# A change to a kernel

A Trainium2 kernel in Tile. Each change is traced through the code before it is run; then its result is given, and at the end why.

## The inputs

From the reference program:

~~~python
D_MODEL = 1024
BATCH = 1
SEQ = 256
DEPTH = 1
GRID_W = 64
CTX_LEN = 256
HEAD_DIM = 64
ATTN_HEADS = 8
ATTN_KV_HEADS = 2
GQA_GROUP = ATTN_HEADS // ATTN_KV_HEADS
RET_HEADS = 8
ATTN_WIDTH = ATTN_HEADS * HEAD_DIM
KV_WIDTH = ATTN_KV_HEADS * HEAD_DIM
RET_WIDTH = RET_HEADS * HEAD_DIM
MIX_WIDTH = ATTN_WIDTH + RET_WIDTH
IN_PROJ_WIDTH = ATTN_WIDTH + 2 * KV_WIDTH + 4 * RET_WIDTH
SPLITS = (ATTN_WIDTH, ATTN_WIDTH + KV_WIDTH, ATTN_WIDTH + 2 * KV_WIDTH,
          ATTN_WIDTH + 2 * KV_WIDTH + RET_WIDTH, ATTN_WIDTH + 2 * KV_WIDTH + 2 * RET_WIDTH,
          ATTN_WIDTH + 2 * KV_WIDTH + 3 * RET_WIDTH)
FFN_HIDDEN = -(-8 * D_MODEL // (3 * 256)) * 256
N_MOD = 6
QBLOCK = 128
RET_CHUNK = 128
ROPE_BASE = 10000.0
ATTN_SCALE = HEAD_DIM ** -0.5
EPS = 1e-6
D_MIX = D_MODEL
HGRN_W = D_MIX // 2
CONV_W = D_MIX - HGRN_W
HGRN_HEADS = 4
HGRN_DV = HGRN_W // HGRN_HEADS
HGRN_DK = 128
HGRN_F = HGRN_HEADS * HGRN_DK
CONV_GROUPS = 8
CONV_K = 3
CHUNK = 64
def setup_inputs(seed=0):
    out = dict(first_inputs(seed))
    for name, value in second_inputs(seed + 1).items():
        if name != "x":
            out[name + "_2"] = value
    return out
def setup_inputs(seed=0):
    import zlib
    import numpy as np
    out = dict(_drawn_inputs(seed))
    spreads = {}
    factors = {'g_post_mix': 2.733,
     'g_post_ffn': 2.841,
     'q_norm_g': 8.0,
     'k_norm_g': 8.0,
     'ffn1_norm_2': 5.902,
     'mix_norm_2': 2.919,
     'lb_param_2': 8.0,
     'hgrn_out_norm_2': 8.0,
     'xattn_norm_2': 8.0,
     'mem_norm_2': 8.0,
     'ffn2_norm_2': 24.046,
     'final_norm_2': 8.085}
    for name, (base, spread) in spreads.items():
        noise = np.random.default_rng([zlib.crc32(name.encode()), seed]).standard_normal(out[name].shape)
        drawn = base * np.exp(spread * noise) if base else spread * noise
        out[name] = __import__('jax').numpy.asarray(drawn.astype(out[name].dtype))
    for name, factor in factors.items():
        out[name] = (out[name] * factor).astype(out[name].dtype)
    return out
~~~

## The kernel

This version passes the check below. Parts that the changes do not touch are left out, as marked.

~~~python
from contextlib import ExitStack
import numpy as np
import concourse.bass as bass
import concourse.tile as tile
from concourse import mybir
from concourse._compat import with_exitstack
F32 = mybir.dt.float32
F32R = mybir.dt.float32r
U32 = mybir.dt.uint32
I32 = mybir.dt.int32
ACTF = mybir.ActivationFunctionType
ALU = mybir.AluOpType
AXX = mybir.AxisListType.X
P = 128
D = 1024
KT = D // P
FF = 2816
NCH = FF // 256
EPS = 1e-6
RING = 8
RAWS = 4
LOOK = 3
AHEAD = 3
COLS = {}
_n = 0
for _name, _w in (("b_mod", 48), ("g_pre_mix", 8), ("g_pre_ffn", 8), ("ffn1_norm_2", 8), ("mix_norm_2", 8),
                  ("xattn_norm_2", 8), ("mem_norm_2", 8), ("ffn2_norm_2", 8), ("c", 8), ("c_ctx", 8),
                  ("lb_param_2", 8), ("conv_w_2", 12)):
    COLS[_name] = _n
    _n += _w
NCOL = _n
ROWS = {}
_n = 0
# ... lines 34 to 38 left out
NROW = _n
K_ID = 0
K_COS = 128
K_SIN = K_COS + 128
K_POS = K_SIN + 128
NKEEP = K_POS + 8
NDIFF = 4 * P
NMASK = 7 * 128
NCONST = NKEEP + NDIFF + NMASK
# ... lines 48 to 73 left out
class Costed:
    def __init__(self, pe):
        self.pe = pe
        self.spent = 0.0
    def matmul(self, out, lhsT, rhs, start, stop):
        n = 1
        for d in rhs.shape[1:]:
            n *= d
        self.spent += n / 2400.0 * (1 if rhs.dtype == F32R else 4) + 0.003
        self.pe.matmul(out=out, lhsT=lhsT, rhs=rhs, start=start, stop=stop)
    def transpose(self, out, in_, ident):
        self.spent += 0.11
        self.pe.transpose(out, in_, ident)
@with_exitstack
def blocks_kernel(ctx: ExitStack, tc: tile.TileContext, a, out):
# ... lines 89 to 93 left out
    const = ctx.enter_context(tc.tile_pool(name="const", bufs=1))
    wp = ctx.enter_context(tc.tile_pool(name="wp", bufs=1))
    sp = ctx.enter_context(tc.tile_pool(name="sp", bufs=1))
    ps = ctx.enter_context(tc.tile_pool(name="ps", bufs=1, space=bass.MemoryType.PSUM))
    serial = [0]
    def nm(base):
        serial[0] += 1
        return f"{base}{serial[0]}"
    def k4(shape=(P, D), dt=F32):
        return sp.tile(list(shape), dt, tag="k4", bufs=7, name=nm("k4_"))
    def kr(shape=(P, D), dt=F32):
        return sp.tile(list(shape), dt, tag="row", bufs=2, name=nm("row_"))
    def km(shape=(P, D), dt=F32):
        return sp.tile(list(shape), dt, tag="macc", bufs=2, name=nm("macc_"))
    def k2(shape=(P, 512), dt=F32):
        return sp.tile(list(shape), dt, tag="k2", bufs=12, name=nm("k2_"))
    def k1(shape=(P, 256), dt=F32):
        return sp.tile(list(shape), dt, tag="k1", bufs=4, name=nm("k1_"))
    def kh(shape=(P, 2, P), dt=F32R):
        return sp.tile(list(shape), dt, tag="kh", bufs=6, name=nm("kh_"))
    def sm(n):
        return sp.tile([P, n], F32, tag="sm", bufs=32, name=nm("sm_"), padded_shape=[P, 16])
    def pmm(shape=(P, 512)):
        return ps.tile(list(shape), F32, tag="mm", bufs=2, name=nm("mm_"))
    def ptp(shape=(P, 4, P)):
        return ps.tile(list(shape), F32, tag="tp", bufs=2, name=nm("tp_"))
    def pacc(shape=(P, 512)):
        return ps.tile(list(shape), F32, tag="acc", bufs=4, name=nm("acc_"))
    keep = const.tile([P, NKEEP], F32, name="keep")
    cols = const.tile([P, NCOL], F32, name="cols")
    small = const.tile([P, 144], F32, name="small")
    ident = keep[:, K_ID:K_ID + P]
    x_res = {t: const.tile([P, D], F32, name=f"x_{t}") for t in "AB"}
    ktm = const.tile([P, 8, 256], F32, name="ktm")
    vm = const.tile([P, 2, D], F32, name="vm")
    ones = const.tile([P, P], F32, name="ones")
    def col(name, j):
        o = COLS[name] + j
        return cols[:, o:o + 1]
    def row_src(name):
        o, w = ROWS[name]
        return a["rows"][o:o + w].partition_broadcast(P)
    order = []
    at = {"dma": 0, "use": 0, "cur": -1, "raw": 0, "live": 0, "look": LOOK}
    class Unit:
        def __init__(self, shape, parts, uses, kind="split"):
            self.shape, self.parts, self.uses, self.kind = shape, parts, uses, kind
            self.ok = False
            self.index = len(order)
            order.append(self)
        def load(self):
            if self.parts is None:
                return
            raw = wp.tile([P, 1024], F32, tag="raw", bufs=RAWS, name=nm("raw_"))
            self.raw = raw.rearrange("p (a b) -> p a b", a=self.shape[0])
            for c0, c1, src in self.parts:
                nc.sync.dma_start(out=self.raw[:, :, c0:c1], in_=src)
        def prepare(self):
            if self.kind == "split":
                hi = wp.tile([P, 1024], F32R, tag="hi", bufs=RING, name=nm("hi_"))
                lo = wp.tile([P, 1024], F32R, tag="lo", bufs=RING, name=nm("lo_"))
                self.hi, self.lo = (z.rearrange("p (a b) -> p a b", a=self.shape[0]) for z in (hi, lo))
                act(out=self.hi, in_=self.raw, func=ACTF.Copy)
                dve.tensor_tensor(out=self.lo, in0=self.raw, in1=self.hi, op=ALU.subtract)
            elif self.kind != "plain":
                self.kind(self)
            self.ok = True
        def get(self):
            assert self.ok
            at["cur"] = max(at["cur"], self.index)
            self.uses -= 1
            if self.uses == 0:
                if self.kind == "split":
                    at["live"] -= 1
                else:
                    at["raw"] -= 1
            return (self.hi, self.lo) if self.kind == "split" else self.raw
    def prefetch():
        while True:
            moved = False
            if at["dma"] < len(order) and (order[at["dma"]].parts is None or at["raw"] < RAWS):
                u = order[at["dma"]]
                u.load()
                at["raw"] += u.parts is not None
                at["dma"] += 1
                moved = True
            if at["use"] < at["dma"] and at["use"] <= at["cur"] + at["look"]:
                u = order[at["use"]]
                if u.kind != "split" or at["live"] < RING:
                    u.prepare()
                    if u.kind == "split":
                        at["live"] += 1
                    if u.kind != "plain" and u.parts is not None:
                        at["raw"] -= 1
                    if u.kind not in ("plain", "split"):
                        at["cur"] = max(at["cur"], u.index) if at["cur"] == u.index - 1 else at["cur"]
                        skipped.add(u.index)
                    at["use"] += 1
                    moved = True
            while at["cur"] + 1 in skipped:
                at["cur"] += 1
            if not moved:
                return
    skipped = set()
    def w_unit(w, r0, kt, c0, width, uses, kind="split"):
        src = w[r0:r0 + kt * P, c0:c0 + width].rearrange("(k p) c -> p k c", p=P)
        return Unit((kt, width), [(0, width, src)], uses, kind)
    clock = [0.0]
    def drive(*gens):
        threads = [[g, 0.0, None] for g in gens]
        idle = 0
        while threads:
            prefetch()
            can = [th for th in threads if th[1] <= clock[0] + 1e-6 and (th[2] is None or th[2].ok)]
            strict = [th for th in can if th[2] is None or th[2].index <= at["cur"]
                      or at["use"] > min(th[2].index + AHEAD, len(order) - 1)]
            can = strict or can
            if can:
                th = can[0]
            else:
                later = [th[1] for th in threads if th[2] is None or th[2].ok]
                assert later, "every thread waits for a unit"
                clock[0] = max(clock[0], min(later))
                continue
            before = pe.spent
            try:
                delay, need = next(th[0])
            except StopIteration:
                threads.remove(th)
                continue
            finally:
                clock[0] += pe.spent - before
            idle = 0 if pe.spent > before else idle + 1
            at["look"] = LOOK + idle // 12
            assert idle < 20000, ("no thread goes on", at, [(th[0].__name__, th[0].gi_frame.f_lineno,
                                  th[2] and (th[2].index, th[2].ok)) for th in threads])
            th[1], th[2] = clock[0] + delay, need
    def until(cond):
        while not cond():
            yield 0.2, None
    def mm3(o, lh, ll, rh, rl, start, stop):
        pe.matmul(out=o, lhsT=lh, rhs=rh, start=start, stop=False)
        pe.matmul(out=o, lhsT=lh, rhs=rl, start=False, stop=False)
        pe.matmul(out=o, lhsT=ll, rhs=rh, start=False, stop=stop)
    def rstd_of(ss, width, n=1):
        v, u, q = sm(n), sm(n), sm(n)
        dve.tensor_scalar(out=v, in0=ss, scalar1=1.0 / width, scalar2=EPS, op0=ALU.mult, op1=ALU.add)
        dve.tensor_scalar(out=u.bitcast(I32), in0=v.bitcast(I32), scalar1=-0.5, scalar2=float(0x5F3759DF),
                          op0=ALU.mult, op1=ALU.add)
        for beta in (3.0, 12.0, 768.0):
            if n == 1:
                dve.scalar_tensor_tensor(out=q, in0=u, scalar=u, in1=v, op0=ALU.mult, op1=ALU.mult)
            else:
                dve.tensor_tensor(out=q, in0=u, in1=u, op=ALU.mult)
                dve.tensor_tensor(out=q, in0=q, in1=v, op=ALU.mult)
            dve.scalar_tensor_tensor(out=u, in0=q, scalar=beta, in1=u, op0=ALU.subtract, op1=ALU.mult)
        dve.tensor_scalar(out=u, in0=u, scalar1=-1.0 / 8192, scalar2=None, op0=ALU.mult)
        return u
    def square_sum(x):
        junk = k4()
        ss = sm(1)
        act(out=junk, in_=x, func=ACTF.Square, accum_out=ss)
        return ss
    def rms(x):
        return rstd_of(square_sum(x), D)
    def t_bank(src, b, m=4):
        t = ptp()
        for j in range(m):
            pe.transpose(t[:, j, :], src[:, (b + j) * P:(b + j + 1) * P], ident)
        return t
    def split_cols(hi, lo, gname, t, b):
        for j in range(4):
            act(out=hi[:, b + j, :], in_=t[:, j, :], func=ACTF.Copy, scale=col(gname, b + j))
        for j in range(4):
            dve.scalar_tensor_tensor(out=lo[:, b + j, :], in0=t[:, j, :], scalar=col(gname, b + j),
                                     in1=hi[:, b + j, :], op0=ALU.mult, op1=ALU.subtract)
    def split_plain(hi, lo, t, b, m=4):
        act(out=hi[:, b:b + m, :], in_=t[:, 0:m, :], func=ACTF.Copy)
        dve.tensor_tensor(out=lo[:, b:b + m, :], in0=t[:, 0:m, :], in1=hi[:, b:b + m, :], op=ALU.subtract)
    def xt_pair():
        return k4((P, 8, P), F32R), k4((P, 8, P), F32R)
    def xj_pair(dt=F32R):
        return tuple(sp.tile([P, 8, 256], dt, tag=f"xj{i}", bufs=1, name=nm(f"xj{i}_")) for i in range(2))
    def bc3(v, n, w):
        return v.unsqueeze(2).to_broadcast([P, n, w])
    def flat(v):
        return v.rearrange("p a b -> p (a b)")
    w_mod, w_in, w_out, wkv = a["w_mod"][0], a["w_in"][0], a["w_out"][0], a["w_kv_mem_2"][0]
    w_in2 = a["w_in_2"][0]
    accs = {}
    done = set()
    x_in = {}
    def mod_unit(j, kt):
        def consume(u):
            for c in ((0, 1) if j < 2 else (0,)):
                s = csil[:, 8 * c + kt:8 * c + kt + 1]
                if kt == 0:
                    accs[j, c] = km()
                    dve.tensor_scalar(out=accs[j, c], in0=u.raw[:, 0, :], scalar1=s, scalar2=None, op0=ALU.mult)
                else:
                    dve.scalar_tensor_tensor(out=accs[j, c], in0=u.raw[:, 0, :], scalar=s, in1=accs[j, c],
                                             op0=ALU.mult, op1=ALU.add)
            if kt == 7:
                done.add(("sum", j))
        Unit((1, D), [(0, D, w_mod[kt * P:(kt + 1) * P, j * D:(j + 1) * D])], 1, consume)
    def load_x(t):
        def consume(u):
            i = "ABCD".index(t)
            src = a["x"] if t in "AB" else a["ctx"]
            x_in[t] = x_res[t] if t in "AB" else k4()
            nc.sync.dma_start(out=x_in[t], in_=src[0, (i % 2) * P:(i % 2 + 1) * P, :])
        Unit(None, None, 1, consume)
    mods = [(j, kt) for j in range(6) for kt in range(8)]
    def some_mod(n=1):
        for _ in range(n):
            if mods:
                mod_unit(*mods.pop(0))
    u_vm, u_km = [], []
    for kt in range(8):
        u_vm.append(w_unit(wkv, kt * P, 1, D, D, 1, "plain"))
        some_mod()
    for j in range(8):
        u_km.append(w_unit(wkv, 0, 8, j * P, P, 1))
        some_mod()
        if j % 2 == 1:
            load_x("CDAB"[j // 2])
    def group(c0, uses):
        g = []
        for i in range(4):
            g.append(w_unit(w_in, 256 * i, 2, c0, 512, uses))
            some_mod()
        return g
    u_kv = [w_unit(w_in, 512 * i, 4, 512, 256, 4) for i in range(2)]
    u_qa, u_kr, u_vr, u_qr, u_gr = group(0, 2), group(1280, 4), group(1792, 4), group(768, 2), group(2304, 2)
    def units8(w, rows=range(8), mod=False):
        g = []
        for i in rows:
            g.append(w_unit(w, P * i, 1, 0, D, 2))
            if mod and len(mods) > 8:
                some_mod()
        return g
    def ffn_units(parts_in, w_down):
        gu, dn = [], [None] * NCH
        def down(c):
            dn[c] = [w_unit(w_down, 256 * c + P * k, 1, 0, D, 2) for k in range(2)]
        for c in range(NCH):
            quad = []
            for i in range(4):
                r = slice(256 * i, 256 * (i + 1))
                parts = []
                for q, (w, off) in enumerate(parts_in):
                    src = w[r, off + 256 * c:off + 256 * (c + 1)].rearrange("(k p) c -> p k c", p=P)
                    parts.append((256 * q, 256 * (q + 1), src))
                quad.append(Unit((2, 512), parts, 2))
            gu.append(quad)
            some_mod()
            if c > 0:
                down(c - 1)
        down(NCH - 1)
        return gu, dn
    def units2(c0):
        return [[w_unit(w_in2, 0, 8, c0 + 256 * i + P * b, P, 1) for b in range(2)] for i in range(2)]
    u_out = units8(w_out, mod=True)
    f0 = ffn_units([(a["w_ffn_in"][0], 0), (a["w_ffn_in"][0], FF)], a["w_ffn_out"][0])
    f1 = ffn_units([(a["ffn1_gate_2"][0], 0), (a["ffn1_up_2"][0], 0)], a["ffn1_down_2"][0])
    u_zi = [w_unit(w_in2, 256 * i, 2, 1024, 512, 2) for i in range(4)]
    u_zg = [w_unit(w_in2, 256 * i, 2, 1536, 512, 2) for i in range(4)]
    u_zf, u_zq, u_zc, u_zu, u_zb = units2(512), units2(0), units2(2560), units2(3072), units2(2048)
    u_out2 = units8(a["w_out_2"][0], (4, 5, 6, 7, 0, 1, 2, 3))
# ... lines 363 to 365 left out
    nc.scalar.dma_start(out=cols, in_=a["cols"])
    mem_t = [k4() for _ in range(2)]
    for i in range(2):
        nc.sync.dma_start(out=mem_t[i], in_=a["mem_2"][0, i * P:(i + 1) * P, :])
    nc.scalar.dma_start(out=keep, in_=a["consts"][:, 0:NKEEP])
    o0 = ROWS["q_norm_g"][0]
    nc.scalar.dma_start(out=small, in_=a["rows"][o0:o0 + 144].partition_broadcast(P))
    pool.memset(ones, 1.0)
    csil = const.tile([P, 16], F32, name="csil")
    act(out=csil, in_=cols[:, COLS["c"]:COLS["c"] + 16], func=ACTF.Silu)
    modc = const.tile([P, 6, 2, 8], F32, name="modc")
    xt, xsT = {}, {}
    mh, ml = xj_pair()
    m32, mem_ss = [], sm(2)
    for i in range(2):
        m = k4((P, 8, P))
        m32.append(m)
        for b in (0, 4):
            t = t_bank(mem_t[i], b)
            for j in range(4):
                g = col("mem_norm_2", b + j)
                if j < 2:
                    act(out=m[:, b + j, :], in_=t[:, j, :], func=ACTF.Copy, scale=g)
                else:
                    dve.tensor_scalar(out=m[:, b + j, :], in0=t[:, j, :], scalar1=g, scalar2=None, op0=ALU.mult)
    for i in range(2):
        act(out=k4(), in_=mem_t[i], func=ACTF.Square, accum_out=mem_ss[:, i:i + 1])
        c = slice(i * P, (i + 1) * P)
        act(out=mh[:, :, c], in_=m32[i], func=ACTF.Copy)
        dve.tensor_tensor(out=ml[:, :, c], in0=m32[i], in1=mh[:, :, c], op=ALU.subtract)
    mem_r = rstd_of(mem_ss, D, 2)
    def memory():
        acc = [[pacc() for _ in range(2)] for _ in range(2)]
        for kt in range(8):
            yield 0, u_vm[kt]
            w = u_vm[kt].get()
            for i in range(2):
                for h in range(2):
                    s = slice(h * 512, (h + 1) * 512)
                    pe.matmul(out=acc[i][h], lhsT=m32[i][:, kt, :], rhs=w[:, 0, s], start=(kt == 0), stop=(kt == 7))
        rows = k1((P, 2, P))
        for i in range(2):
            for h in range(2):
                act(out=vm[:, i, h * 512:(h + 1) * 512], in_=acc[i][h], func=ACTF.Copy, scale=mem_r[:, i:i + 1])
            pool.tensor_scalar(out=rows[:, i, :], in0=ident, scalar1=mem_r[:, i:i + 1], scalar2=None, op0=ALU.mult)
        yield 0, u_km[0]
        t = ptp((P, 256))
        pe.matmul(out=t, lhsT=ones, rhs=flat(rows), start=True, stop=True)
        rbc = k1()
        act(out=rbc, in_=t, func=ACTF.Copy)
        for j in range(8):
            yield 0, u_km[j]
            hi, lo = u_km[j].get()
            if j % 2 == 0:
                t = pmm((P, 2, 256))
            for k in range(8):
                mm3(t[:, j % 2, :], hi[:, k, :], lo[:, k, :], mh[:, k, :], ml[:, k, :], k == 0, k == 7)
            if j % 2 == 1:
                dve.tensor_tensor(out=ktm[:, j - 1:j + 1, :], in0=t, in1=rbc.unsqueeze(1).to_broadcast([P, 2, 256]),
                                  op=ALU.mult)
        done.add("memory")
    def inputs():
        for t in "CDAB":
            yield from until(lambda: t in x_in)
            ss = square_sum(x_in[t])
            yield 0, None
            r = rstd_of(ss, D)
            xs = k4()
            act(out=xs, in_=x_in[t], func=ACTF.Copy, scale=r)
            yield 4, None
            y = k4((P, 8, P))
            for b in (0, 4):
                tb = t_bank(xs, b)
                act(out=y[:, b:b + 4, :], in_=tb, func=ACTF.Copy)
                yield 0.5, None
            xsT[t] = y
    def mod_cols(j):
        for c in ((0, 1) if j < 2 else (0,)):
            acc = accs.pop((j, c))
            t = ptp((P, 8))
            for k in range(8):
                pe.matmul(out=t[:, k:k + 1], lhsT=acc[:, k * P:(k + 1) * P], rhs=ones[:, 0:1], start=True, stop=True)
            b = cols[:, COLS["b_mod"] + 8 * j:COLS["b_mod"] + 8 * j + 8]
            dve.tensor_tensor(out=modc[:, j, c, :], in0=t, in1=b, op=ALU.add)
    def mod_scale(j, gname):
        for c in ((0, 1) if j < 2 else (0,)):
            g = cols[:, COLS[gname]:COLS[gname] + 8]
            dve.scalar_tensor_tensor(out=modc[:, j, c, :], in0=modc[:, j, c, :], scalar=1.0, in1=g,
                                     op0=ALU.add, op1=ALU.mult)
    gtg = {}
    def mod_row(j, name, bname, gname):
        acc = accs.pop((j, 0))
        b = km()
        nc.scalar.dma_start(out=b, in_=row_src(bname))
        g = kr()
        nc.scalar.dma_start(out=g, in_=row_src(gname))
        yield 2.5, None
        for h in range(2):
            s = slice(h * 512, (h + 1) * 512)
            t = ptp((P, 512))
            pe.matmul(out=t, lhsT=ones, rhs=acc[:, s], start=True, stop=True)
            dve.tensor_tensor(out=b[:, s], in0=t, in1=b[:, s], op=ALU.add)
            dve.tensor_tensor(out=g[:, s], in0=g[:, s], in1=b[:, s], op=ALU.mult)
            yield 0, None
        gtg[name] = g
    def modulation():
        for j in range(6):
            yield from until(lambda: ("sum", j) in done)
            if j == 2:
                yield from mod_row(2, "m", "b_gt_m", "g_post_mix")
# ... lines 476 to 483 left out
    mod_thread = modulation()
    def modulated(hi, lo, src, j, c, b):
        y = k2((P, 4, P))
        for i in range(4):
            s1, s2 = modc[:, j + 1, c, b + i:b + i + 1], modc[:, j, c, b + i:b + i + 1]
            dve.tensor_scalar(out=y[:, i, :], in0=src[:, i, :], scalar1=s1, scalar2=s2, op0=ALU.mult, op1=ALU.add)
        act(out=hi[:, b:b + 4, :], in_=y, func=ACTF.Copy)
        dve.tensor_tensor(out=lo[:, b:b + 4, :], in0=y, in1=hi[:, b:b + 4, :], op=ALU.subtract)
    lg = const.tile([P, 16], F32, name="lg")
    dec = const.tile([P, 8, 8], F32, name="dec")
    rope = const.tile([P, 3, 2, 2, 64], F32, name="rope")
    lb = const.tile([P, 3, 4], F32, name="lb")
    def small_tables():
# ... lines 497 to 525 left out
        dve.tensor_scalar(out=lb[:, 1, :], in0=lb[:, 0, :], scalar1=-1.0, scalar2=1.0, op0=ALU.mult, op1=ALU.add)
    def tables(kind, i):
        if kind == "r":
            return keep[:, K_COS + 64 * i:K_COS + 64 * i + 64], keep[:, K_SIN + 64 * i:K_SIN + 64 * i + 64]
        return rope[:, kind, i, 0, :], rope[:, kind, i, 1, :]
    def do_rope(dst, src, n, kind, i):
        t1, t2 = tables(kind, i)
        tmp = k2((P, n, 64))
        def bc(t, w):
            return t.unsqueeze(1).to_broadcast([P, n, w])
        dve.tensor_tensor(out=dst, in0=src, in1=bc(t1, 64), op=ALU.mult)
        dve.tensor_tensor(out=tmp[:, :, 0:32], in0=src[:, :, 32:64], in1=bc(t2[:, 0:32], 32), op=ALU.mult)
        dve.tensor_tensor(out=tmp[:, :, 32:64], in0=src[:, :, 0:32], in1=bc(t2[:, 32:64], 32), op=ALU.mult)
        dve.tensor_tensor(out=dst, in0=dst, in1=tmp, op=ALU.add)
    def head_squares(ss, src, n, width):
        sq = k2((P, n, width))
        act(out=sq, in_=src, func=ACTF.Square)
        dve.tensor_reduce(out=ss, in_=sq, axis=AXX, op=ALU.add)
    st = {}
    def proj(t, units, width, delay=0):
        o = pacc((P, width))
        kt = 0
        for u in units:
            yield delay, u
            delay = 0
            hi, lo = u.get()
            for k in range(u.shape[0]):
                mm3(o, xt[t][0][:, kt, :], xt[t][1][:, kt, :], hi[:, k, :], lo[:, k, :], kt == 0, kt == 7)
                kt += 1
        st["o"] = o
    def v3(o):
        return o.rearrange("p (n d) -> p n d", d=64)
    key_tile = {"C": 0, "D": 1, "A": 2, "B": 3}
    qT, vr, gr, kfb, att_o, att_l, attT, retT = {}, {}, {}, {}, {}, {}, {}, {}
    def projections():
# ... lines 561 to 622 left out
        for i, t in enumerate("CDAB"):
# ... lines 624 to 626 left out
            if t in "CD":
                tb = t_bank(flat(kk["AB"[i]]), 0)
                act(out=krT[:, :, i * P:(i + 1) * P], in_=tb, func=ACTF.Copy)
        qq = {}
        for i, t in enumerate("AB"):
            yield from proj(t, u_qr, 512)
            qq[t] = k2((P, 8, 64))
            do_rope(qq[t], v3(st["o"]), 8, "r", i)
        o = pacc((P, 8, 64))
        for h in range(8):
            for i, t in enumerate("CD"):
                pe.matmul(out=o[:, h, :], lhsT=flat(kfb[t][:, h]), rhs=vr[t][:, h, :], start=(i == 0), stop=(i == 1))
        st["state"] = state = k2((P, 8, 64))
        act(out=state, in_=o, func=ACTF.Copy)
        st["qq"] = qq
        done.add("qr")
        for i, t in enumerate("AB"):
            yield from proj(t, u_gr, 512)
            gr[t] = k2((P, 8, 64))
            act(out=flat(gr[t]), in_=st["o"], func=ACTF.Silu)
        done.add("gr")
    def attention(t):
        yield from until(lambda: "q" in done)
        kT, va = st["kT"], st["va"]
        att_o[t] = pacc((P, 8, 64))
        att_l[t] = sm(8)
        for h in range(8):
            g, j = divmod(h, 4)
            s = pmm()
            sl = slice(64 * g, 64 * g + 64)
            pe.matmul(out=s, lhsT=qT[t][sl, j, :], rhs=flat(kT[sl]), start=True, stop=True)
            m = sm(1)
            dve.tensor_reduce(out=m, in_=s, axis=AXX, op=ALU.max)
            dve.tensor_scalar(out=m, in0=m, scalar1=-0.125, scalar2=None, op0=ALU.mult)
            p = k2()
            act(out=p, in_=s, func=ACTF.Exp, scale=0.125, bias=m, accum_out=att_l[t][:, h:h + 1])
            yield 2.4, None
            tb = t_bank(p, 0)
            pT = k2((P, 4, P))
            act(out=pT, in_=tb, func=ACTF.Copy)
            yield 1.0, None
            for i in range(4):
                pe.matmul(out=att_o[t][:, h, :], lhsT=pT[:, i, :], rhs=va[:, i, 64 * g:64 * g + 64],
                          start=(i == 0), stop=(i == 3))
        r = sm(8)
        dve.reciprocal(out=r, in_=att_l[t])
        y = k2((P, 8, 64))
        dve.tensor_tensor(out=y, in0=att_o[t], in1=bc3(r, 8, 64), op=ALU.mult)
        yield 1.5, None
        attT[t] = (k2((P, 4, P), F32R), k2((P, 4, P), F32R))
        split_plain(*attT[t], t_bank(flat(y), 0), 0)
        done.add(("att", t))
    def retention():
        yield from until(lambda: "qr" in done)
        qq, state, krT = st["qq"], st["state"], st["krT"]
        dist = k2((P, 4, P))
        nc.scalar.dma_start(out=dist, in_=a["consts"][:, NKEEP:NKEEP + NDIFF].rearrange("p (a b) -> p a b", a=4))
        j0, j1 = xj_pair(F32)
        qrT = j1[:, 0:4, :]
        qf = j1[:, 4:8, :].rearrange("p a (e b d) -> p (a e) b d", b=2, d=64)
        qfT = {}
        for i, t in enumerate("AB"):
            yield 1, None
            act(out=qrT[:, :, i * P:(i + 1) * P], in_=t_bank(flat(qq[t]), 0), func=ACTF.Copy)
            for b in range(2):
                dve.tensor_tensor(out=qf[:, :, b, :], in0=qq[t], in1=bc3(dec[:, 2 * b + i, :], 8, 64), op=ALU.mult)
            yield 1.5, None
            qfT[t] = j0[:, 4 * i:4 * i + 4, :].rearrange("p a (b c) -> p (a b) c", b=2)
            for b in (0, 4):
                act(out=qfT[t][:, b:b + 4, :], in_=t_bank(qf.rearrange("p n b d -> p (n b d)"), b), func=ACTF.Copy)
                yield 0.5, None
        yield from until(lambda: ("att", "A") in done and ("att", "B") in done and "gr" in done)
        ret_o = {t: pacc((P, 8, 64)) for t in "AB"}
        def decays(h):
            e1, e2, off = k1((P, P)), k1((P, P)), k1((P, 2, P))
            f, b = lg[:, h:h + 1], lg[:, 8 + h:9 + h]
            act(out=e1, in_=dist[:, 0, :], func=ACTF.Exp, scale=f)
            act(out=e2, in_=dist[:, 1, :], func=ACTF.Exp, scale=b)
            act(out=off[:, 0, :], in_=dist[:, 2, :], func=ACTF.Exp, scale=f)
            act(out=off[:, 1, :], in_=dist[:, 3, :], func=ACTF.Exp, scale=b)
            dve.tensor_tensor(out=e1, in0=e1, in1=e2, op=ALU.mult)
            dve.tensor_tensor(out=e1, in0=e1, in1=ident, op=ALU.add)
            return e1, off
# ... lines 710 to 723 left out
        for h in range(8):
# ... lines 725 to 728 left out
            wh = w.pop(h)
            for i, t in enumerate("AB"):
                o = ret_o[t][:, h, :]
                pe.matmul(out=o, lhsT=qfT[t][:, h, :], rhs=state[:, h, :], start=True, stop=False)
                for k, u in enumerate("AB"):
                    pe.matmul(out=o, lhsT=wh[:, 2 * k + i, :], rhs=vr[u][:, h, :], start=False, stop=(k == 1))
        mu, ss, y = sm(16), sm(16), {}
        for i, t in enumerate("AB"):
            m = mu[:, 8 * i:8 * i + 8]
            dve.tensor_reduce(out=m, in_=ret_o[t], axis=AXX, op=ALU.add)
            dve.tensor_scalar(out=m, in0=m, scalar1=1.0 / 64, scalar2=None, op0=ALU.mult)
            y[t] = k2((P, 8, 64))
            dve.tensor_tensor(out=y[t], in0=ret_o[t], in1=bc3(m, 8, 64), op=ALU.subtract)
            head_squares(ss[:, 8 * i:8 * i + 8], y[t], 8, 64)
            dve.tensor_tensor(out=y[t], in0=y[t], in1=gr[t], op=ALU.mult)
        done.add("ret_o")
        r = rstd_of(ss, 64, 16)
        for i, t in enumerate("AB"):
            dve.tensor_tensor(out=y[t], in0=y[t], in1=bc3(r[:, 8 * i:8 * i + 8], 8, 64), op=ALU.mult)
        yield 6, None
        for t in "AB":
            hl = (k2((P, 4, P), F32R), k2((P, 4, P), F32R))
            split_plain(*hl, t_bank(flat(y[t]), 0), 0)
            retT[t] = hl
            yield 0, None
    def lin8(units, parts, acc, delay=0, wait=None):
        for kt, u in enumerate(units):
            if kt == 4 and wait:
                yield from until(wait)
                delay = 1.0
            yield delay, u
            delay = 0
            hi, lo = u.get()
            lh, ll = parts(kt)
            for h in range(2):
                s = slice(h * 512, (h + 1) * 512)
                mm3(acc[h], lh, ll, hi[:, 0, s], lo[:, 0, s], kt == 0, kt == 7)
    def post(t, acc, gate):
        ss = sm(2)
        for h in range(2):
            act(out=k2(), in_=acc[h], func=ACTF.Square, accum_out=ss[:, h:h + 1])
        s1 = sm(1)
        dve.tensor_tensor(out=s1, in0=ss[:, 0:1], in1=ss[:, 1:2], op=ALU.add)
        r = rstd_of(s1, D)
        for h in range(2):
            s = slice(h * 512, (h + 1) * 512)
            tmp = k2()
            dve.scalar_tensor_tensor(out=tmp, in0=acc[h], scalar=r, in1=gate[:, s], op0=ALU.mult, op1=ALU.mult)
            dve.tensor_tensor(out=x_res[t][:, s], in0=x_res[t][:, s], in1=tmp, op=ALU.add)
    def add_res(t, acc, scale=None):
        for h in range(2):
            s = slice(h * 512, (h + 1) * 512)
            if scale is None:
                dve.tensor_tensor(out=x_res[t][:, s], in0=x_res[t][:, s], in1=acc[h], op=ALU.add)
            else:
                dve.scalar_tensor_tensor(out=x_res[t][:, s], in0=acc[h], scalar=scale, in1=x_res[t][:, s],
                                         op0=ALU.mult, op1=ALU.add)
    def ffn(xh, xl, units, rstd, acc, delay):
        gu, dn = units
        hvs, hts = {}, {}
        def turn(c):
            hv = hvs.pop(c)
            hts[c] = (kh(), kh())
            split_plain(*hts[c], t_bank(hv, 0, 2), 0, 2)
        def down(c, delay=0):
            for k in range(2):
                yield delay, dn[c][k]
                delay = 0
                hi, lo = dn[c][k].get()
                hh, hl = hts[c]
                for h in range(2):
                    s = slice(h * 512, (h + 1) * 512)
                    mm3(acc[h], hh[:, k, :], hl[:, k, :], hi[:, 0, s], lo[:, 0, s],
                        c == 0 and k == 0, c == NCH - 1 and k == 1)
            hts.pop(c)
        for c in range(NCH):
            for i in range(4):
                yield delay, gu[c][i]
                delay = 0
                if i == 0:
                    o = pmm()
                hi, lo = gu[c][i].get()
                for k in range(2):
                    kt = 2 * i + k
                    mm3(o, xh[:, kt, :], xl[:, kt, :], hi[:, k, :], lo[:, k, :], kt == 0, kt == 7)
                if i == 0 and c > 0:
                    turn(c - 1)
            sl, hv = k1(), k1()
            act(out=sl, in_=o[:, 0:256], func=ACTF.Silu, scale=rstd)
            dve.scalar_tensor_tensor(out=hv, in0=o[:, 256:512], scalar=rstd, in1=sl, op0=ALU.mult, op1=ALU.mult)
            hvs[c] = hv
            if c > 0:
                yield from down(c - 1)
        yield 0.2, None
        turn(NCH - 1)
        yield from down(NCH - 1, 1.2)
    def norm_t(t, gname):
        xh, xl = xt_pair()
        yield 0.7, None
        split_cols(xh, xl, gname, t_bank(x_res[t], 0), 0)
        yield 0.2, None
        split_cols(xh, xl, gname, t_bank(x_res[t], 4), 4)
        st[t] = xh, xl, rms(x_res[t])
    def scaled(t):
        r = rms(x_res[t])
        xs = k4()
        for h in range(2):
            s = slice(h * 512, (h + 1) * 512)
            act(out=xs[:, s], in_=x_res[t][:, s], func=ACTF.Copy, scale=r)
        return xs
    def pacc2():
        return [pacc() for _ in range(2)]
# ... lines 841 to 847 left out
        xs = scaled(t)
# ... lines 849 to 864 left out
        xs = scaled(t)
# ... lines 866 to 877 left out
        for u, kind in ((u_zi, 0), (u_zg, 1)):
# ... lines 879 to 889 left out
    def joint(us):
        o = pacc((P, 2, 256))
        for b, u in enumerate(us):
            for half in range(2):
                yield 0, u
                if half == 0:
                    hi, lo = u.get()
                for k in range(4 * half, 4 * half + 4):
                    mm3(o[:, b, :], hi[:, k, :], lo[:, k, :], hj["h"][:, k, :], hj["l"][:, k, :], k == 0, k == 7)
        st["o"] = o
# ... lines 900 to 995 left out
    def seg2(t):
# ... lines 997 to 999 left out
        acc = pacc2()
        def parts(k):
            if k < 4:
                return tuple(z[:, k, c] for z in st["yc"])
            return tuple(z[:, k - 4, :] for z in yhT[t])
# ... lines 1005 to 1075 left out
_BIG = ["x", "ctx", "w_mod", "w_in", "w_out", "w_ffn_in", "w_ffn_out", "mem_2", "ffn1_gate_2", "ffn1_up_2",
# ... lines 1077 to 1087 left out
    rows = np.zeros((NROW,), np.float32)
# ... lines 1089 to 1097 left out
def kernel(**inputs):
# ... lines 1099 to 1105 left out
    for name, v in data.items():
        arrays[f"in_{name}_dram"] = v
        args[name] = nc.dram_tensor(f"in_{name}_dram", v.shape, mybir.dt.from_np(v.dtype), kind="ExternalInput").ap()
    out = nc.dram_tensor("out_0_dram", (1, 256, D), F32, kind="ExternalOutput").ap()
# ... lines 1110 to 1114 left out
MANUAL = True
~~~

## The check

Each version is built for the chip and then run in the instruction-level simulator with its race detector on. The run must end, and the outputs must be finite and agree with the reference within bounds. A version can fail by a data race, a semaphore race, a deadlock, NaN or inf, wrong values, a read of memory that it has not written, or a refusal by the build. The simulator fills memory that was never written with NaN and refuses most reads of bytes that still belong to an earlier tile. Tile gives a tile its slot at its first write; tiles of one tag take their slots in the order in which the code first writes them, while other ready work may be reordered; a deadlock over slots is found when the kernel is built. The race detector takes semaphore waits and drains, with what follows from them, as order. Queue order serves between TensorE's matmuls and transposes, except in the row-tile case below; on another engine it does not order a compute instruction's write after an earlier compute instruction's read, whatever the distance. It also counts as data races, when nothing orders them, two engines on one PSUM bank and 32-partition quadrant, reads included; two matmuls from different row tiles of one tiling mode into one bank and quadrant; and two Pool instructions in which different Q7 cores both read or both write the same 16 partitions, the cores being counted from each operand's start partition. A wait on an engine's compute instruction covers its earlier compute instructions. Most reads of SBUF or PSUM bytes last written under another tensor's name are refused, padding included.

## Change 1, to the kernel above

~~~diff
--- before.py
+++ after.py
@@ -19,8 +19,9 @@
 EPS = 1e-6
 RING = 8
 RAWS = 4
-LOOK = 3
+LOOK = 6
 AHEAD = 3
+PACE = 1.1
 COLS = {}
 _n = 0
 for _name, _w in (("b_mod", 48), ("g_pre_mix", 8), ("g_pre_ffn", 8), ("ffn1_norm_2", 8), ("mix_norm_2", 8),
@@ -134,16 +135,16 @@
         o, w = ROWS[name]
         return a["rows"][o:o + w].partition_broadcast(P)
     order = []
-    at = {"dma": 0, "use": 0, "cur": -1, "raw": 0, "live": 0, "look": LOOK}
+    at = {"dma": 0, "use": 0, "cur": -1, "raw": 0, "live": 0, "look": LOOK, "next": 0.0}
+    clock = [0.0]
     class Unit:
-        def __init__(self, shape, parts, uses, kind="split"):
+        def __init__(self, shape, parts, uses, kind="split", cost=0.0):
             self.shape, self.parts, self.uses, self.kind = shape, parts, uses, kind
             self.ok = False
+            self.cost = PACE if kind == "split" else 0.0 if kind == "plain" or not parts else cost
             self.index = len(order)
             order.append(self)
         def load(self):
-            if self.parts is None:
-                return
             raw = wp.tile([P, 1024], F32, tag="raw", bufs=RAWS, name=nm("raw_"))
             self.raw = raw.rearrange("p (a b) -> p a b", a=self.shape[0])
             for c0, c1, src in self.parts:
@@ -171,19 +172,20 @@
     def prefetch():
         while True:
             moved = False
-            if at["dma"] < len(order) and (order[at["dma"]].parts is None or at["raw"] < RAWS):
+            if at["dma"] < len(order) and (not order[at["dma"]].parts or at["raw"] < RAWS):
                 u = order[at["dma"]]
                 u.load()
-                at["raw"] += u.parts is not None
+                at["raw"] += bool(u.parts)
                 at["dma"] += 1
                 moved = True
-            if at["use"] < at["dma"] and at["use"] <= at["cur"] + at["look"]:
+            if at["use"] < at["dma"] and at["use"] <= at["cur"] + at["look"] and clock[0] >= at["next"]:
                 u = order[at["use"]]
                 if u.kind != "split" or at["live"] < RING:
                     u.prepare()
+                    at["next"] = max(at["next"], clock[0] - 1) + u.cost
                     if u.kind == "split":
                         at["live"] += 1
-                    if u.kind != "plain" and u.parts is not None:
+                    if u.kind != "plain" and u.parts:
                         at["raw"] -= 1
                     if u.kind not in ("plain", "split"):
                         at["cur"] = max(at["cur"], u.index) if at["cur"] == u.index - 1 else at["cur"]
@@ -198,26 +200,25 @@
     def w_unit(w, r0, kt, c0, width, uses, kind="split"):
         src = w[r0:r0 + kt * P, c0:c0 + width].rearrange("(k p) c -> p k c", p=P)
         return Unit((kt, width), [(0, width, src)], uses, kind)
-    clock = [0.0]
     def drive(*gens):
-        threads = [[g, 0.0, None] for g in gens]
+        threads = [[g, 0.0, None, False] for g in gens]
         idle = 0
         while threads:
             prefetch()
             can = [th for th in threads if th[1] <= clock[0] + 1e-6 and (th[2] is None or th[2].ok)]
-            strict = [th for th in can if th[2] is None or th[2].index <= at["cur"]
+            strict = [th for th in can if th[2] is None or th[2].index <= at["cur"] or th[3]
                       or at["use"] > min(th[2].index + AHEAD, len(order) - 1)]
             can = strict or can
             if can:
                 th = can[0]
             else:
                 later = [th[1] for th in threads if th[2] is None or th[2].ok]
-                assert later, "every thread waits for a unit"
-                clock[0] = max(clock[0], min(later))
+                clock[0] = max(clock[0], min(min(later, default=1e9), clock[0] + 0.2))
+                idle += 1
                 continue
             before = pe.spent
             try:
-                delay, need = next(th[0])
+                delay, need, *urgent = next(th[0])
             except StopIteration:
                 threads.remove(th)
                 continue
@@ -227,7 +228,7 @@
             at["look"] = LOOK + idle // 12
             assert idle < 20000, ("no thread goes on", at, [(th[0].__name__, th[0].gi_frame.f_lineno,
                                   th[2] and (th[2].index, th[2].ok)) for th in threads])
-            th[1], th[2] = clock[0] + delay, need
+            th[1], th[2], th[3] = clock[0] + delay, need, bool(urgent)
     def until(cond):
         while not cond():
             yield 0.2, None
@@ -295,14 +296,17 @@
                                              op0=ALU.mult, op1=ALU.add)
             if kt == 7:
                 done.add(("sum", j))
-        Unit((1, D), [(0, D, w_mod[kt * P:(kt + 1) * P, j * D:(j + 1) * D])], 1, consume)
+        Unit((1, D), [(0, D, w_mod[kt * P:(kt + 1) * P, j * D:(j + 1) * D])], 1, consume, 2.2 if j < 2 else PACE)
     def load_x(t):
         def consume(u):
-            i = "ABCD".index(t)
-            src = a["x"] if t in "AB" else a["ctx"]
+            done.add(("x", t))
+        i = "ABCD".index(t)
+        src = a["x"] if t in "AB" else a["ctx"]
+        u = Unit(None, [], 1, consume)
+        def load():
             x_in[t] = x_res[t] if t in "AB" else k4()
             nc.sync.dma_start(out=x_in[t], in_=src[0, (i % 2) * P:(i % 2 + 1) * P, :])
-        Unit(None, None, 1, consume)
+        u.load = load
     mods = [(j, kt) for j in range(6) for kt in range(8)]
     def some_mod(n=1):
         for _ in range(n):
@@ -312,11 +316,11 @@
     for kt in range(8):
         u_vm.append(w_unit(wkv, kt * P, 1, D, D, 1, "plain"))
         some_mod()
+        if kt in (1, 2, 3, 4):
+            load_x("CDAB"[kt - 1])
     for j in range(8):
-        u_km.append(w_unit(wkv, 0, 8, j * P, P, 1))
-        some_mod()
-        if j % 2 == 1:
-            load_x("CDAB"[j // 2])
+        u_km.append(w_unit(wkv, 0, 8, j * P, P, 1, "plain"))
+        some_mod(2 if j in (1, 2, 3) else 1 if j in (0, 4) else 0)
     def group(c0, uses):
         g = []
         for i in range(4):
@@ -375,7 +379,6 @@
     act(out=csil, in_=cols[:, COLS["c"]:COLS["c"] + 16], func=ACTF.Silu)
     modc = const.tile([P, 6, 2, 8], F32, name="modc")
     xt, xsT = {}, {}
-    mh, ml = xj_pair()
     m32, mem_ss = [], sm(2)
     for i in range(2):
         m = k4((P, 8, P))
@@ -390,10 +393,6 @@
                     dve.tensor_scalar(out=m[:, b + j, :], in0=t[:, j, :], scalar1=g, scalar2=None, op0=ALU.mult)
     for i in range(2):
         act(out=k4(), in_=mem_t[i], func=ACTF.Square, accum_out=mem_ss[:, i:i + 1])
-        c = slice(i * P, (i + 1) * P)
-        act(out=mh[:, :, c], in_=m32[i], func=ACTF.Copy)
-        dve.tensor_tensor(out=ml[:, :, c], in0=m32[i], in1=mh[:, :, c], op=ALU.subtract)
-    mem_r = rstd_of(mem_ss, D, 2)
     def memory():
         acc = [[pacc() for _ in range(2)] for _ in range(2)]
         for kt in range(8):
@@ -403,40 +402,45 @@
                 for h in range(2):
                     s = slice(h * 512, (h + 1) * 512)
                     pe.matmul(out=acc[i][h], lhsT=m32[i][:, kt, :], rhs=w[:, 0, s], start=(kt == 0), stop=(kt == 7))
+            if kt == 5:
+                mem_r = rstd_of(mem_ss, D, 2)
         rows = k1((P, 2, P))
         for i in range(2):
             for h in range(2):
                 act(out=vm[:, i, h * 512:(h + 1) * 512], in_=acc[i][h], func=ACTF.Copy, scale=mem_r[:, i:i + 1])
             pool.tensor_scalar(out=rows[:, i, :], in0=ident, scalar1=mem_r[:, i:i + 1], scalar2=None, op0=ALU.mult)
-        yield 0, u_km[0]
-        t = ptp((P, 256))
-        pe.matmul(out=t, lhsT=ones, rhs=flat(rows), start=True, stop=True)
         rbc = k1()
-        act(out=rbc, in_=t, func=ACTF.Copy)
         for j in range(8):
             yield 0, u_km[j]
-            hi, lo = u_km[j].get()
+            w = u_km[j].get()
+            if j == 1:
+                t = ptp((P, 256))
+                pe.matmul(out=t, lhsT=ones, rhs=flat(rows), start=True, stop=True)
+                act(out=rbc, in_=t, func=ACTF.Copy)
             if j % 2 == 0:
-                t = pmm((P, 2, 256))
-            for k in range(8):
-                mm3(t[:, j % 2, :], hi[:, k, :], lo[:, k, :], mh[:, k, :], ml[:, k, :], k == 0, k == 7)
+                o = pmm((P, 2, 256))
+            for i in range(2):
+                for k in range(8):
+                    pe.matmul(out=o[:, j % 2, i * P:(i + 1) * P], lhsT=w[:, k, :], rhs=m32[i][:, k, :],
+                              start=(k == 0), stop=(k == 7))
             if j % 2 == 1:
-                dve.tensor_tensor(out=ktm[:, j - 1:j + 1, :], in0=t, in1=rbc.unsqueeze(1).to_broadcast([P, 2, 256]),
+                dve.tensor_tensor(out=ktm[:, j - 1:j + 1, :], in0=o, in1=rbc.unsqueeze(1).to_broadcast([P, 2, 256]),
                                   op=ALU.mult)
         done.add("memory")
     def inputs():
-        for t in "CDAB":
-            yield from until(lambda: t in x_in)
-            ss = square_sum(x_in[t])
-            yield 0, None
-            r = rstd_of(ss, D)
+        ss = sm(4)
+        for i, t in enumerate("CDAB"):
+            yield from until(lambda: ("x", t) in done)
+            act(out=kr(), in_=x_in[t], func=ACTF.Square, accum_out=ss[:, i:i + 1])
+        yield 2, None
+        r = rstd_of(ss, D, 4)
+        for i, t in enumerate("CDAB"):
             xs = k4()
-            act(out=xs, in_=x_in[t], func=ACTF.Copy, scale=r)
+            act(out=xs, in_=x_in[t], func=ACTF.Copy, scale=r[:, i:i + 1])
             yield 4, None
             y = k4((P, 8, P))
             for b in (0, 4):
-                tb = t_bank(xs, b)
-                act(out=y[:, b:b + 4, :], in_=tb, func=ACTF.Copy)
+                act(out=y[:, b:b + 4, :], in_=t_bank(xs, b), func=ACTF.Copy)
                 yield 0.5, None
             xsT[t] = y
     def mod_cols(j):
@@ -660,11 +664,11 @@
             dve.tensor_scalar(out=m, in0=m, scalar1=-0.125, scalar2=None, op0=ALU.mult)
             p = k2()
             act(out=p, in_=s, func=ACTF.Exp, scale=0.125, bias=m, accum_out=att_l[t][:, h:h + 1])
-            yield 2.4, None
+            yield 3.2, None
             tb = t_bank(p, 0)
             pT = k2((P, 4, P))
             act(out=pT, in_=tb, func=ACTF.Copy)
-            yield 1.0, None
+            yield 1.8, None
             for i in range(4):
                 pe.matmul(out=att_o[t][:, h, :], lhsT=pT[:, i, :], rhs=va[:, i, 64 * g:64 * g + 64],
                           start=(i == 0), stop=(i == 3))
@@ -756,7 +760,7 @@
             if kt == 4 and wait:
                 yield from until(wait)
                 delay = 1.0
-            yield delay, u
+            yield delay, u, True
             delay = 0
             hi, lo = u.get()
             lh, ll = parts(kt)
@@ -792,7 +796,10 @@
             split_plain(*hts[c], t_bank(hv, 0, 2), 0, 2)
         def down(c, delay=0):
             for k in range(2):
-                yield delay, dn[c][k]
+                if c < NCH - 2:
+                    yield delay, dn[c][k]
+                else:
+                    yield delay, dn[c][k], True
                 delay = 0
                 hi, lo = dn[c][k].get()
                 hh, hl = hts[c]
~~~

### Trace

1. Hunks in order.
 - Constants: `LOOK` 3→6, new `PACE`.
 - `Unit`: gains `cost`; `load` loses its `parts is None` return.
 - `prefetch`: tests `parts` by truth, and gates `prepare` on `at["next"]`.
 - `drive`: a fourth field `urgent`; waiting now steps the clock by at most 0.2 instead of asserting.
 - `mod_unit`: a cost. `load_x`: DMA moves from prepare to load; tag k4 for C and D, `x_res` for A and B.
 - Unit order: `load_x` after vm units 1 to 4; `u_km` becomes "plain" (tag raw), with 1,2,2,2,1 mods.
 - Setup: `mh, ml` (tags xj0, xj1) removed; `mem_r` moves into `memory`.
 - `memory`: key product in fp32 from `m32`; the ptp broadcast moves to j == 1.
 - `inputs`: one `rstd_of` over `ss` [P,4]; junk squares in tag row.
 - Attention delays 2.4→3.2 and 1.0→1.8; `lin8` and late `down` yield `True`.

2. New `Unit` fields. `u = Unit(None, [], 1, consume)` followed by `u.load = load` puts an instance attribute over the method, so `u.load()` in `prefetch` runs the closure. Would `Unit.load` iterate None anywhere? The only printed None was in `load_x`, now `[]`. The `raw` counter adds `bool([])` = 0 and subtracts under `u.parts`, also 0, so it balances. `clock` is now defined before any use.

3. Raw accounting for plain `u_km`. Load adds 1; prepare subtracts nothing because the kind is "plain"; `get` with `uses` 1→0 takes the `else` and subtracts 1. A fifth raw tile is loaded only after a reader of an earlier one has been traced: for plain units, though, `get` comes just before the matmuls in the same generator step, and no prefetch runs in between. The four slots are therefore consistent. `self.raw` is shaped by a=8, so `w[:, k, :]` is [128,128].

4. Pacing loop. `at["next"] = max(at["next"], clock[0] - 1) + u.cost`: the first split unit at clock 0 gives 1.1, and prepare stops until clock 1.1. If every thread waits, the clock steps 0.2 and the gate opens after six steps. `look` is not refreshed on this path, so could a lone waiting thread spin? Prepare also needs `use <= cur + 6` and `live < RING`. Threads call for units in list order, and skipped units advance `cur`, so the awaited unit lies within the window; the `live` bound is the old one. On the printed lines the wait ends.

5. Key product. For j=0, i=0: eight matmuls, start at k=0, stop at k=7, into `o[:, 0, 0:128]`; then i=1 into 128:256; j=1 fills the second half. [128,2,256] fp32 is 2048 bytes, one bank. Do the four `start=True` flags hurt each other? The Trainium skill's PSUM page says `first_mm` clears the bits of the whole bank but not the data, and only an open group loses its sum. Each group is finished before the next starts, so all four survive. Values: w columns j·128.. against tokens i·128.., the same layout as with `mh`. Both operands are F32, like the value product above it.

6. `rbc` and `mem_r`. `mem_r` is bound at kt == 5, read after the loop by `act` and `pool.tensor_scalar` from SBUF. `rbc = k1()` is created early and first written in the j == 1 branch; its first read is `dve.tensor_tensor` in the same trip, after that write. j=3,5,7 read it again. No unwritten read.

7. `inputs`. `act(..., accum_out=ss[:, i:i + 1])` fills all four columns before `rstd_of(ss, D, 4)`. With n=4 the tensor_tensor branch is taken, as `mem_ss` takes it with 2. Is `x_in` written first? `done.add(("x", t))` comes at prepare, which follows load, and Tile orders the read after the DMA. Junk `kr()` tiles have no reader; the two row slots rotate, long before `mod_row` takes one for a gate.

8. k4 slots (7). First writes: mem0, mem1, m32 twice, two junks, xC as the seventh; xD is the eighth and needs one of mem or junk, which depend only on the setup work. Then xsC, yC, xsD, yD, xsA, yA, xsB, yB. `m32` now lives until the last key product. At yD: two m32, xD, xsC or xsD, yC; xC is gone after xsC. At yB: two m32, yC, yD, yA, xsB, yB = 7. It fits exactly, with xsA free once transposed.

9. What if `projections` adds an `xt_pair` before `memory` ends? Then eight are wanted if yC and yD are still held. The dangerous cycle would be two ptp tiles stuck behind a y tile while `memory`'s later ptp tile is needed to release `m32`. When can modulation columns exist? The last j=1 mod follows `u_km[4]`. Had km1 to km4 been unread, they would hold all four raws, so that mod could not load. Hence km1's `get`, and with it `t = ptp((P, 256))`, is traced before any modulated tile whose columns come from j=1. After that `memory` needs no ptp.

10. macc slots (2). j=0 takes both; j=1's first write needs `mod_cols(0)`, which needs a ptp tile. If `memory`'s ptp comes first, its matmul reads only `ones` and `rows`, not `w`, so it does not wait for the raw load behind the blocked mod. No cycle. For j=2, `b = km()` competes with acc3; acc2 is released by the two `mod_row` matmuls, which fit in two ptp slots. Trouble would need acc4 first written before `b`, eight paced mods later, while the modulation thread polls every 0.2. The printed pace makes that remote; part of `modulation` is left out.

11. xj tags: removing `mh, ml` frees them for `projections`; nothing printed reads the old tiles afterwards. The waits that left with the block guarded only those bytes.

12. Attention delays and `urgent`. These change trace order only. `next(th[0])` is unpacked as `delay, need, *urgent`, which accepts pairs and triples, and `yield from` forwards both. Order affects k2 (12 slots) and pacc (4): attention p and pT of two threads, `qq`, `state`, `gr`, `dist` and `attT` can be close to twelve. `lin8` with two pacc tiles beside `ret_o` with two makes four. Whether the second `lin8` is held until `"ret_o"` is in left-out lines of `seg1`; `projections` and `retention` are partly left out too. This stays open.

13. Weighing. No wrong index, unwritten read or illegal operand was found, and Tile generates the waits. The remaining possible fault is a slot deadlock at build from the changed trace order. The riskiest new access is `m32` held through the key product; seven k4 tiles and the `at["raw"] < RAWS` test close it. A pass is the likelier forecast, with a deadlock as the main alternative.

Verdict before the run: it passes the check (chance of passing: 70 in 100).

### Result

The version passed the check.

## Why change 1 passed

A near version deadlocked:

~~~text
DeadlockException: Deadlock detected!
Tile k4_40_246 (needed by I-247, InstActivation from kernel.py::435) is waiting for a slot of tag 'k4' of pool 'sp' (bufs=7); all of that tag's slots are held by k4_18_147, k4_26_162, k4_30_179, k4_33_192, k4_37_234, k4_4_89, k4_7_108.
Tile raw_54_319 (needed by I-320, InstDMACopy from kernel.py::151) is waiting for a slot of tag 'raw' of pool 'wp' (bufs=4); all of that tag's slots are held by raw_44_267, raw_45_271, raw_50_294, raw_51_298.
If the tiles on a line above must be live at the same time, raise bufs= for their tag or give some of them another tag.
  line 1117, in kernel: with tile.TileContext(nc) as tc:
~~~

From that version to this one:

~~~diff
--- before.py
+++ after.py
@@ -429,9 +429,8 @@
         done.add("memory")
     def inputs():
-        ss, y = sm(4), {}
+        ss = sm(4)
         for i, t in enumerate("CDAB"):
             yield from until(lambda: ("x", t) in done)
-            y[t] = k4((P, 8, P))
-            act(out=y[t].rearrange("p a b -> p (a b)"), in_=x_in[t], func=ACTF.Square, accum_out=ss[:, i:i + 1])
+            act(out=kr(), in_=x_in[t], func=ACTF.Square, accum_out=ss[:, i:i + 1])
         yield 2, None
         r = rstd_of(ss, D, 4)
@@ -440,8 +439,9 @@
             act(out=xs, in_=x_in[t], func=ACTF.Copy, scale=r[:, i:i + 1])
             yield 4, None
+            y = k4((P, 8, P))
             for b in (0, 4):
-                act(out=y[t][:, b:b + 4, :], in_=t_bank(xs, b), func=ACTF.Copy)
+                act(out=y[:, b:b + 4, :], in_=t_bank(xs, b), func=ACTF.Copy)
                 yield 0.5, None
-            xsT[t] = y[t]
+            xsT[t] = y
     def mod_cols(j):
         for c in ((0, 1) if j < 2 else (0,)):
~~~

The tightest place is tag `k4` with 7 slots, because `m32` now lives until the last key product. Two lines keep it right. `act(out=kr(), ...)` puts the junk squares in tag `row`, and `y = k4((P, 8, P))` is first written only after its own `xs`. xC is then read by xsC before any y is written. At yB the count is two m32, yC, yD, yA, xsB and yB: exactly seven.

The near version wrote its squares into `y[t]`, so four k4 tiles had to be first written before any `xs`. By the `nm` serials, k4_4 and k4_7 are the m32 tiles. The other five holders are likely xC, xD, yC, yD and yA, and k4_40 is yB, waiting at its Square. xC and xD are freed by xsC and xsD, which are k4 tiles written after yB. m32 is freed by key products that still need raw loads, and the message shows raw_54 waiting too. What holds each raw tile is not named.

The rule that tiles of one tag are first written in code order comes from the stated check; the slot counts come from the code and the message.

On a chip. No chip run of this version is shown, and a pass in the simulator leaves that open.

The trace in hindsight. Step 8 decided it: its order, with each y after its `xs`, and its seven tiles at yB recount correctly. Step 7 adds that the junk goes to tag row, though neither step says what four early k4 tiles would have done. Step 8's list at yD is loose: it still names xD, which xsD has read before yD is written, and it omits yD itself.

Step 4 is false at "the first split unit at clock 0 gives 1.1": vm and km units are plain, so the first unit with a cost is the mod after `u_vm[0]`, which sets `at["next"]` to 2.2. Its conclusion stands.

Step 9 recounts: eight mods follow vm units, eight follow km0 to km4.

The pass settles steps 10 and 12 for this build; step 10 called its case remote on pacing alone, and both lean on left-out parts of `modulation`, `seg1`, `projections` and `retention`.

To carry over. When a change lengthens the life of tiles in a full tag, list that tag's first writes in code order and check that, wherever all its slots are held and another is wanted, some holder's last access can run without a later slot of the tag. Scratch outputs written early count as holders when the same tile is kept for a later result.
